# A change to a kernel

A Trainium2 kernel in raw Bass. Each change is traced through the code before it is run; then its result is given, and at the end why.

## The inputs

From the reference program:

~~~python
D_MODEL = 1024
BATCH = 1
SEQ = 256
DEPTH = 2
HEAD_DIM = 64
N_BRANCH = 4
BRANCH_WIDTH = D_MODEL // N_BRANCH
POOL_WINDOWS = (2, 4, 8, 16)
N_POOL_GROUPS = len(POOL_WINDOWS)
POOL_GROUP = BRANCH_WIDTH // N_POOL_GROUPS
CONV_K = 3
MOBA_HEADS = BRANCH_WIDTH // HEAD_DIM
MOBA_BLOCK = 256
MOBA_TOPK = 3
MOBA_Q_CHUNK = 64
FOX_HEADS = BRANCH_WIDTH // HEAD_DIM
FOX_Q_BLOCK = 128
D_FF = 4 * D_MODEL
ROPE_THETA = 500000.0
ROPE_DIM = HEAD_DIM // 4
ALPHA = (2 * DEPTH) ** 0.25
BETA = (8 * DEPTH) ** -0.25
LN_EPS = 1e-5
FORGET_BIAS_INIT = 2.0
IN_SPLIT_WIDTHS = (BRANCH_WIDTH,) * 10 + (FOX_HEADS, N_BRANCH * D_MODEL)
IN_WIDTH = 10 * BRANCH_WIDTH + FOX_HEADS + N_BRANCH * D_MODEL
FORGET_COL0 = 10 * BRANCH_WIDTH
GRID_W = 64
CTX_LEN = 256
DIFF_HEADS = 4
DIFF_V_DIM = 2 * HEAD_DIM
WIN_Q_HEADS = 8
WIN_KV_HEADS = 2
WINDOW = 128
WIN_BLOCK = 128
Q_BLOCK = 128
ROPE_BASE = 10000.0
DIFF_QK_W = DIFF_HEADS * 2 * HEAD_DIM
DIFF_VW = DIFF_HEADS * DIFF_V_DIM
N_GROUPS = 4
def setup_inputs(seed=0):
    out = dict(first_inputs(seed))
    for name, value in second_inputs(seed + 1).items():
        if name != "x":
            out[name + "_2"] = value
    return out
def setup_inputs(seed=0):
    import zlib
    import numpy as np
    out = dict(_drawn_inputs(seed))
    spreads = {}
    factors = {'pool_scale': 6.766,
     'b_up': 6.095,
     'ctx_2': 2.795,
     'attn_lambda_2': 45.306,
     'attn_subln_g_2': 35.561,
     'attn_sink_2': 8.0,
     'hy_conv_b_2': 8.0,
     'hy_ffn_b_2': 6.314,
     'hy_sin_freq_2': 8.0,
     'mod_b_2': 2.842}
    for name, (base, spread) in spreads.items():
        noise = np.random.default_rng([zlib.crc32(name.encode()), seed]).standard_normal(out[name].shape)
        drawn = base * np.exp(spread * noise) if base else spread * noise
        out[name] = jnp.asarray(drawn.astype(out[name].dtype))
    for name, factor in factors.items():
        out[name] = (out[name] * factor).astype(out[name].dtype)
    return out
~~~

## The kernel

This version passes the check below. Parts that the changes do not touch are left out, as marked.

~~~python
import itertools
import math
from contextlib import ExitStack
import numpy as np
import concourse.bass as bass
from concourse import mybir
F32 = mybir.dt.float32
I32 = mybir.dt.int32
ALU = mybir.AluOpType
ACT = mybir.ActivationFunctionType
AX = mybir.AxisListType
P = 128
D = 1024
N = 256
TT = N // P
KC = D // P
HD = 64
DFF = 4 * D
NE = 16
# ... lines 20 to 23 left out
SLOTS = 6
RING = 4096
# ... lines 26 to 43 left out
def offsets(table):
    at, out = 0, {}
# ... lines 46 to 120 left out
    for L in range(4):
# ... lines 122 to 126 left out
MOD_STEPS = modulation_steps()
FIRST_STEPS = 4
DOWN_BOTH = 5
def mod_slots():
    at, out = FIRST_STEPS, {}
    for l in range(2):
        beside = [("in", l, j) for j in range(13) if l or j >= 5] + [("up", l, j) for j in range(8)] \
            + [("dn", l, j) for j in range(7)]
        for key in beside:
            if at < len(MOD_STEPS):
                out[key] = at
                at += 1
    assert at == len(MOD_STEPS)
    return out
MOD_SLOTS = mod_slots()
def plan_pieces():
    out = []
    def step(key):
        if key in MOD_SLOTS:
            L, j, which = MOD_STEPS[MOD_SLOTS[key]]
            if which == "x":
                out.append(("ada", L, j))
    def add(*key):
# ... lines 150 to 158 stand in the diff
            out.append(("br", l, n))
            step(("in", l, 5 + 2 * n))
            add("in", l, 6 + 2 * n)
        out += [("wo", l, h) for h in range(2)]
# ... lines 163 to 166 left out
    for l in (2, 3):
        if l == 2:
            out += [("ain", 0, j) for j in range(5)] + [("hyc", 0, 0), ("wo", 2, 0), ("wo", 2, 1), ("ffo", 0, 0)]
            out += [("stage", 0, o) for o in range(2)]
# ... lines 171 to 173 left out
        while len(out) % SLOTS:
            out.append(None)
        out += [("moe", l, k) for k in range(SLOTS)]
    place, uses, pieces = {}, [0] * SLOTS, []
    for i, key in enumerate(out):
        s = i % SLOTS
        if key is not None:
            uses[s] += {"stage": 0, "ffo": 2}.get(key[0], 1)
            place[key] = (s, uses[s])
            pieces.append(key)
            if key[0] == "moe" and key[2] == SLOTS - 1:
                uses = [u + NE - 1 for u in uses]
    return pieces, place
def build(nc, a, out):
    pieces, place = plan_pieces()
    ctx = ExitStack()
    with ctx:
        def sb(name, shape, dt=F32):
            return ctx.enter_context(nc.sbuf_tensor(name, shape, dt))
        def sem(name):
            return ctx.enter_context(nc.semaphore(name))
        ring = sb("ring", [P, SLOTS, RING])
        small = sb("small", [P, SMALL_W])
        const = sb("const", [P, CONST_W])
        X = sb("X", [P, TT, D])
        XN = sb("XN", [P, TT, D])
        UT = sb("UT", [P, KC, N])
        lnrow = sb("lnrow", [P, 2, D])
        grow = sb("grow", [P, D])
        diag = sb("diag", [P, D])
        acc = sb("acc", [P, 2, 512])
        trig = sb("trig", [P, 2, N])
        modc = sb("modc", [P, 4, 48])
        modx = sb("modx", [P, 16])
        cact = sb("cact", [P, 24])
# ... lines 209 to 229 left out
        def view(at, *dims):
            n = math.prod(dims)
            assert at + n <= ART, (at, dims)
            v = arena[:, at:at + n]
            if len(dims) == 2:
                v = v.rearrange("p (a b) -> p a b", b=dims[1])
            if len(dims) == 3:
                v = v.rearrange("p (a b c) -> p a b c", b=dims[1], c=dims[2])
            return v
        def S(name, i=0, n=None):
            o, w = SMALL[name]
            return small[:, o + i:o + (w if n is None else i + n)]
        def C(name, i=0, n=None):
            o, w = CONST[name]
            return const[:, o + i:o + (w if n is None else i + n)]
        posi = view(0, N).bitcast(I32)
        share = view(1024, 2, 512)
        XW = view(0, TT, D)
        PR = view(0, 16, N)
        VV = view(4096, 2, TT, N)
        Y = view(5120, 8, N)
        SM1, P1, PT1 = view(7168, 2, 256), view(7680, 4, 256), view(8704, 2, 256)
        padA, padB = view(7168, 2, 272), view(7712, 2, 272)
        fg = view(9216, 4, N)
# ... lines 254 to 269 left out
        SY = view(8192, TT, D)
        DY = UT[:, :, :].rearrange("p (t c) n -> p t (c n)", t=TT)
# ... lines 272 to 274 left out
        squares, rms_diag = acc, diag
        rms8 = sb("rms8", [P, 2, 8])
        kspec = nc.dram_tensor("filter_spectra", (P, 2, RING), F32, kind="Internal").ap()
        ftm = acc
# ... lines 279 to 281 left out
        ACC = view(2048, TT, D)
# ... lines 283 to 292 left out
        PW = view(8682, TT, 2 * CAP)
        SW = view(8938, N)
        YS = view(9194, 512)
        flag = sb("flag", [P, 1], I32)
# ... lines 297 to 302 stand in the diff
        evicted = [sem(f"bank_evicted{i}") for i in range(BANKS + 2)]
        angle_ready = sem("angle_ready")
        trig_ready = sem("trig_ready")
        cact_ready = sem("cond_act_ready")
        acc_ready = sem("ada_sum_ready")
# ... lines 308 to 350 left out
        for L in (2, 3):
# ... lines 352 to 360 left out
        NPRO, NREST = 3, 4
        group_of, group_n, group_uses = {}, [0], [0] * (BANKS + 2)
        released = {}
        def piece(eng, key):
            s, use = place[key]
            eng.wait_ge(slot_full[s], 16 * use)
            return ring[:, s, :]
        def take(pe, name, hold=None):
            if hold is None:
                b = group_n[0] % BANKS
                group_n[0] += 1
            else:
                b = BANKS + hold
            if group_uses[b]:
                pe.wait_ge(evicted[b], group_uses[b])
            group_uses[b] += 1
            group_of[name] = (b, group_uses[b])
            return banks[:, b, :]
        def finish(ins, name):
            ins.then_inc(full[group_of[name][0]], 1)
        def filled(eng, name):
            b, use = group_of[name]
            eng.wait_ge(full[b], use)
            return banks[:, b, :]
        def emptied(ins, name):
            ins.then_inc(evicted[group_of[name][0]], 1)
        def wait_evicted(eng, name):
            b, use = group_of[name]
            eng.wait_ge(evicted[b], use)
        def release(key, name):
            b, use = group_of[name]
            released[key] = (full[b], use)
# ... lines 393 to 441 left out
        UNIT_BASE = {0: 0, 1: 16, 2: 32}
# ... lines 443 to 474 left out
            return OUT_SRC[L][:, k, t * P:t * P + P]
        block = ctx.enter_context(nc.Block())
        @block.tensor
        def _(pe):
# ... lines 479 to 485 stand in the diff
                    g = ("ada", L, j, which)
                    bank = take(pe, g, None if turning else n % 2)
                    pe.wait_ge(acc_ready, n + 1)
                    own = quarters(acc[:, n % 2, :]) if L >= 2 and 6 <= j < 10 else \
                        acc[:, n % 2, :].rearrange("p (q c) -> p q c", c=P)
                    for q in range(4):
                        x = mm(bank[:, q:q + 1], own[:, q, :], C("ones", 0, 1), True, True)
                    finish(x, g)
                    released[("ada", L, j)] = (acc_ready, n + 1)
                    summed[0] = n + 1
            def beside(*key, turning=False):
                if key in MOD_SLOTS:
                    modulation(MOD_SLOTS[key], turning)
            def gate_rows(L, i):
                for h in range(2):
                    g = ("rows", L, i, h)
                    bank = take(pe, g, h)
# ... lines 503 to 509 stand in the diff
                    for bank, c2 in groups:
                        for c in range(2):
                            k = 2 * c2 + c
                            chunk = quarters(src[:, t, k // 4 * 512:k // 4 * 512 + 512])[:, k % 4, :] if by4 else \
# ... lines 514 to 520 stand in the diff
            def turn_tile(name, src, t, ready, count):
                pe.wait_ge(ready, count)
                for h in range(2):
                    bank = take(pe, (name, t, h))
                    for c in range(4):
                        x = nc.tensor.transpose(bank[:, c * P:c * P + P], src[:, t, (4 * h + c) * P:(4 * h + c + 1) * P],
                                                C("ident"))
                    finish(x, (name, t, h))
            def pair_feature(g, w, col, src):
                bank = take(pe, g)
                for c in range(2):
                    for k in range(KC):
                        x = mm(bank[:, c * N:c * N + N], w[:, k, col + c * P:col + c * P + P], src[:, k, :],
                               k == 0, k == KC - 1)
                finish(x, g)
            def pair_tile(bank, name, w, col, t):
                for c in range(2):
                    for k in range(KC):
                        if c == 0 and k % 4 == 0:
                            wait_evicted(pe, (name, t, k // 4))
                        x = mm(bank[:, c * N + t * P:c * N + t * P + P], w[:, k, col + c * P:col + c * P + P],
                               UT[:, k, t * P:t * P + P], k == 0, k == KC - 1)
                return x
            def first_pieces(name, kind, l, src, ready, count):
                groups = [(kind, l, j, q) for j in range(2) for q in range(2)]
                held = []
# ... lines 547 to 563 left out
            def wview(key, cols=512):
                return piece(pe, key)[:, 0:8 * cols].rearrange("p (k n) -> p k n", n=cols)
            def attention(L, extra=None):
                us = numbered(L)
                for s, _, tr, pv in attention_steps(us):
# ... lines 569 to 586 left out
                    if pv is not None:
# ... lines 588 to 592 left out
                        p0, p1, col = u["at"]
# ... lines 594 to 615 left out
            def gated_branch(l, i):
                n, hf, dc = i // 8, i // 4 % 2, i % 4
                key = ("in", l, 5 + 2 * n + hf)
# ... lines 619 to 627 left out
                bank = take(pe, g)
                for k in range(KC):
                    mm(bank[:, 0:N], w[:, k, dc * P:dc * P + P], UT[:, k, :], k == 0, k == KC - 1)
# ... lines 631 to 633 left out
                finish(x, g)
                if dc == 3:
                    release(key, g)
                    beside(*key, turning=i < 16)
                    if hf == 1:
                        release(("br", l, n), g)
            def output_product(L):
                w = [wview(("wo", L, hf)) for hf in range(2)]
                for t in range(TT):
                    for hf in range(2):
                        g = ("wo", L, hf, t)
                        bank = take(pe, g)
                        for k in range(KC):
                            x = mm(bank, wo_lhs(L, k, t), w[hf][:, k, :], k == 0, k == KC - 1)
                        finish(x, g)
                for hf in range(2):
                    release(("wo", L, hf), ("wo", L, hf, 1))
# ... lines 651 to 662 stand in the diff
                        if (j, q) in ((3, 0), (4, 1)):
                            two_values(g, w, q * N, UT)
                        else:
                            pair_feature(g, w, q * N, UT)
                    release(("in", l, j), g)
                    beside("in", l, j)
                    if j == 2:
                        g = ("forget", l)
                        bank = take(pe, g)
                        wf = S(f"wforget{l}").rearrange("p (k n) -> p k n", n=4)
                        for k in range(KC):
# ... lines 674 to 679 stand in the diff
                            bank = take(pe, g)
                            x = mm(bank, C("perm1"), PR[:, 8 + 2 * n:10 + 2 * n, :], True, True)
                            finish(x, g)
                g = ("pool", l)
                bank = take(pe, g)
                pe.wait_ge(pool_ready, l + 1)
                wp = S(f"wpool{l}").rearrange("p (c d) -> p c d", d=HD)
# ... lines 687 to 689 left out
                finish(x, g)
# ... lines 691 to 739 left out
            def mixture(L):
# ... lines 741 to 779 left out
                def slot(s, more):
                    _, use = place[("moe", L, s)]
                    pe.wait_ge(slot_full[s], 16 * use + more)
# ... lines 783 to 865 left out
            def scores(two):
                held = [take(pe, ("s",) + u["name"]) for u in two]
# ... lines 868 to 873 left out
            def filter_group(kind, o, hf, i, n):
# ... lines 875 to 877 left out
                if kind == "ff":
                    ffo = piece(pe, ("ffo", 0, 0))
# ... lines 880 to 902 left out
            def weigh_pair(p, two):
# ... lines 904 to 910 left out
                for t in range(4):
                    for m, u in enumerate(todo):
                        p0, p1, col = u["at"]
# ... lines 914 to 1031 left out
            def hyena_block():
# ... lines 1033 to 1042 left out
                for o in range(2):
# ... lines 1044 to 1067 left out
                    for c2 in range(4):
                        if c2 % 2 == 0:
                            pe.wait_ge(spec_ready, 4 * o + c2 + 2)
# ... lines 1071 to 1093 left out
        def _(act):
            steps = [0]
            def link(ins):
                steps[0] += 1
                ins.then_inc(act_step, 1)
                act.wait_ge(act_step, steps[0])
            A = nc.scalar.activation
            def modulate(name, dst, L, shift, cols=None):
                cols = modc[:, L, :] if cols is None else cols
                for c2 in (0, 1):
                    bank = filled(act, (name, c2))
                    for c in range(2):
                        k = 2 * c2 + c
                        x = A(dst[:, k, :], bank[:, c * N:c * N + N], ACT.Identity,
                              bias=cols[:, shift + k:shift + k + 1], scale=cols[:, shift + 8 + k:shift + 9 + k])
                    emptied(x, (name, c2))
            def modulate_tile(name, L, shift, t, halves):
                for h in halves:
                    bank = filled(act, (name, t, h))
                    for c in range(4):
                        k = 4 * h + c
                        x = A(UT[:, k, t * P:t * P + P], bank[:, c * P:c * P + P], ACT.Identity,
                              bias=modc[:, L, shift + k:shift + k + 1], scale=modc[:, L, shift + 8 + k:shift + 9 + k])
                    emptied(x, (name, t, h))
            def gate_rows(L, i, scale=1.0):
                if 2 * L + i:
                    act.wait_ge(x_ready, 2 * (2 * L + i))
# ... lines 1121 to 1133 stand in the diff
                    norms[0] += 1
                    act.wait_ge(var_ready, norms[0])
                    A(std[:, t:t + 1], mv[:, t, 1:2], ACT.Sqrt, bias=C("eps")).then_inc(std_ready, 1)
            def biased(g, dst, b0):
                bank = filled(act, g)
                for c in range(2):
                    x = A(dst[:, c, :], bank[:, c * N:c * N + N], ACT.Identity, bias=b0[:, c:c + 1])
                emptied(x, g)
            def copied(g, dst):
                emptied(A(dst, filled(act, g), ACT.Copy), g)
            def attention(L, extra=None):
                us = numbered(L)
                sm, pr, pt = attention_tiles(L)
                for _, e, tr, _ in attention_steps(us):
                    if e is not None:
# ... lines 1149 to 1152 left out
                        col = UNIT_BASE[L] + n
                        x = A(pr[:, prob_slot(L, u), 0:nk], src, ACT.Exp, bias=smax[:, col:col + 1],
                              accum_out=ssum[:, col:col + 1])
# ... lines 1156 to 1158 left out
                    if tr is not None:
                        u = us[tr]
                        bank = filled(act, ("t",) + u["name"])
                        emptied(A(pt[:, u["turn"] % 2, 0:u["nk"]], bank[:, 0:u["nk"]], ACT.Copy), ("t",) + u["name"])
                    if e is not None and extra is not None:
                        extra(e)
            def gate(l, i):
# ... lines 1166 to 1171 left out
                A(gs[:, i % 2, :], bank[:, 0:N], ACT.Tanh, bias=bhalf[:, 32 * l + i:32 * l + i + 1], scale=0.5)\
                    .then_inc(gate_ready, 1)
            def forget_softplus(l):
                bank = filled(act, ("forget", l))
                x = A(fg[0:4, 0, :], bank[0:4, 0:N], ACT.Identity, bias=S(f"bforget{l}")[0:4, :])
                emptied(x, ("forget", l))
                wait_evicted(act, ("forget", l))
                link(A(fg[0:4, 1, :], fg[0:4, 0, :], ACT.Abs))
                link(A(fg[0:4, 1, :], fg[0:4, 1, :], ACT.Exp, scale=-1.0))
                A(fg[0:4, 1, :], fg[0:4, 1, :], ACT.Ln, bias=C("ones", 0, 1)[0:4, :]).then_inc(softplus_ready, 1)
# ... lines 1182 to 1191 stand in the diff
                biased(("in", l, 0, 0), PR[:, 0:2], b[:, 0:2])
                biased(("in", l, 0, 1), PR[:, 2:4], b[:, 2:4])
                biased(("in", l, 1, 0), PR[:, 4:6], b[:, 4:6])
                biased(("in", l, 1, 1), PR[:, 6:8], b[:, 6:8])
                biased(("in", l, 2, 1), PR[:, 10:12], b[:, 10:12])
                forget_softplus(l)
                copied(("in", l, 3, 0), VV[:, 0, :, :].rearrange("p t n -> p (t n)"))
                biased(("in", l, 4, 0), PR[:, 14:16], b[:, 16:18])
                copied(("in", l, 4, 1), VV[:, 1, :, :].rearrange("p t n -> p (t n)"))
                bank = filled(act, ("pool", l))
                for c in range(2):
                    x = A(Y[:, c, :], bank[:, c * N:c * N + N], ACT.Copy, scale=S(f"pscale{l}", c, 1))
                emptied(x, ("pool", l))
                attention(l, lambda s: gate(l, s))
                for m in range(2):
# ... lines 1207 to 1209 left out
                    for c in range(2):
                        x = A(Y[:, 4 + 2 * m + c, :], bank[:, c * N:c * N + N], ACT.Identity, bias=bv[:, c:c + 1])
# ... lines 1212 to 1216 left out
                wait_evicted(act, ("ada", l, 9, "x"))
# ... lines 1218 to 1220 left out
                for i in range(16):
# ... lines 1222 to 1225 left out
                    for c in range(2):
                        x = A(rt[:, i % 2, c * N:c * N + N], bank[:, c * N:c * N + N], ACT.Relu,
                              bias=S(f"bup{l}", 2 * i + c, 1))
                    emptied(x, g)
                gate_rows(l, 1)
                if l == 0:
                    norm_std(0, 0)
                    wait_evicted(act, ("ada", 1, 3, "x"))
# ... lines 1234 to 1238 left out
            def mixture(L):
                act.wait_ge(rlog_ready, L - 1)
                A(rt_small[:, 2:4, :], rt_small[:, 0:2, :], ACT.Exp).then_inc(rexp_ready, 1)
# ... lines 1242 to 1245 left out
                def grouped():
                    def evict(name, e, dst, func=ACT.Copy):
# ... lines 1248 to 1252 left out
                        A(dst, src, func).then_inc(m["g_evicted"][b], 1)
# ... lines 1254 to 1258 left out
                def dense():
                    with act.Fori(0, NE) as e:
                        for gi in range(8):
                            b, r = gi % BANKS, gi // BANKS
                            act.wait_ge(m["d_full"][b], 1 + r + e * 2)
                            A(sg[:, b, :], banks[:, b, 0:N], ACT.Silu).then_inc(m["d_silu"], 1)
# ... lines 1265 to 1269 left out
            def exponents(u):
                n = u["n"]
                col = UNIT_BASE[2] + n
                act.wait_ge(max_ready, col + 1)
# ... lines 1274 to 1279 left out
            def spectrum(kind, o, hf, kt, n):
                if kind == "spec":
                    at = 2048 * n + 1024 * kt + 512 * hf
# ... lines 1283 to 1286 left out
            def sine(i):
                act.wait_ge(sine_arg, i + 1)
                r, dst = (HD, hid[:, 0, :]) if i < 2 else (P, hid_sum)
                A(dst[0:r], hid[0:r, 1, :], ACT.Sin).then_inc(sine_done, 1)
            def attention_block():
                act.wait_ge(x_ready, 2 * 4)
                act.dma_start(XN[:, :, :], a["ctx_2"].rearrange("b (t p) d -> p (b t) d", p=P)).then_inc(ctx_loaded, 16)
                wait_evicted(act, ("ada", 2, 9, "x"))
# ... lines 1295 to 1335 left out
            def hyena_block():
                wait_evicted(act, ("ada", 3, 9, "x"))
# ... lines 1338 to 1345 left out
            A(cact[:, :], small[:, 0:24], ACT.Silu).then_inc(cact_ready, 1)
            for l in range(2):
                link(A(bhalf[:, 32 * l:32 * l + 32], S(f"bgate{l}"), ACT.Copy, scale=0.5))
# ... lines 1349 to 1351 left out
            modulate(("m", 2), UT, 2, 24)
# ... lines 1353 to 1355 left out
            modulate(("m", 3), UT, 3, 24)
# ... lines 1357 to 1359 left out
        def _(dve):
            steps = [0]
            V = nc.vector
            def link(ins):
                steps[0] += 1
                ins.then_inc(dve_step, 1)
                dve.wait_ge(dve_step, steps[0])
            def reduced(x, t):
                link(V.tensor_scalar(t, x, 1.0 / (2 * math.pi), MAGIC, ALU.mult, ALU.add))
                link(V.tensor_scalar(t, t, MAGIC, None, ALU.subtract))
# ... lines 1370 to 1376 stand in the diff
                    g = ("ada", L, j, which)
                    dst = modc[:, L, 4 * j:4 * j + 4] if which == "x" else modx[:, 4 * j:4 * j + 4]
                    one = 1.0 if j in (2, 3, 8, 9) else 0.0
# ... lines 1380 to 1402 stand in the diff
                L, j, which = MOD_STEPS[n]
                if part == 0:
                    mod_evict(n - 1)
                w = piece(dve, ("ada", L, j)).rearrange("p (k n) -> p k n", n=512)
                c0 = 0 if L < 2 else 8 if which == "x" else 16
                dst = acc[:, n % 2, :]
                for k in (2 * part, 2 * part + 1):
                    if k == 0:
                        x = V.tensor_scalar(dst, w[:, 0, :], cact[:, c0:c0 + 1], None, ALU.mult)
                    else:
                        x = V.scalar_tensor_tensor(out=dst, in0=w[:, k, :], scalar=cact[:, c0 + k:c0 + k + 1],
# ... lines 1414 to 1416 left out
                    else:
                        x.then_inc(acc_ready, 1)
            def beside(*key, flush=None):
                if key in MOD_SLOTS:
                    if flush == "first":
                        mod_evict(MOD_SLOTS[key])
                    mod_step(MOD_SLOTS[key])
                    if flush == "last":
                        mod_evict(MOD_SLOTS[key])
            def gate_diag(L, i):
                c0 = 16 + 24 * i
                wait_evicted(dve, ("ada", L, 5 + 6 * i, "x"))
                if 2 * L + i:
                    wait_evicted(dve, ("rows",) + ((L, 0) if i else (L - 1, 1)) + (1,))
# ... lines 1431 to 1459 left out
            def finish_tiles(name, gate, tmp, k, plain=None):
                wait_evicted(dve, ("rows",) + gate + (1,))
# ... lines 1462 to 1473 left out
            def modulate(name, dst, L, shift, cols=None):
                cols = modc[:, L, :] if cols is None else cols
                for c2 in (2, 3):
                    bank = filled(dve, (name, c2))
                    for c in range(2):
                        k = 2 * c2 + c
                        x = V.tensor_scalar(dst[:, k, :], bank[:, c * N:c * N + N], cols[:, shift + 8 + k:shift + 9 + k],
                                            cols[:, shift + k:shift + k + 1], ALU.mult, ALU.add)
                    emptied(x, (name, c2))
# ... lines 1483 to 1505 left out
            def attention(L, extra=None):
                us = numbered(L)
                sm, pr, _ = attention_tiles(L)
                for s in range(len(us) + 1):
                    if s < len(us):
                        u = us[s]
                        n, nk, g = u["n"], u["nk"], ("s",) + u["name"]
                        col = smax[:, UNIT_BASE[L] + n:UNIT_BASE[L] + n + 1]
                        bank = filled(dve, g)
                        if u["mask"] is None:
                            V.tensor_reduce(col, bank[:, 0:nk], AX.X, ALU.max, negate=True).then_inc(max_ready, 1)
                        else:
                            emptied(V.tensor_tensor_reduce(out=sm[:, n % 2, 0:nk], in0=bank[:, 0:nk], in1=u["mask"],
                                                           scale=1.0, scalar=-3e38, op0=ALU.add, op1=ALU.max,
# ... lines 1520 to 1566 left out
            def forget_bias(l):
# ... lines 1568 to 1570 left out
                for h in range(4):
                    g = ("cumrow", l, h // 2)
                    bank = filled(dve, g)
                    for i in range(TT):
                        nk = P * (i + 1)
                        o = h % 2 * N
                        x = V.scalar_tensor_tensor(out=fmask[:, h, P * i:P * i + nk], in0=bank[:, o:o + nk],
                                                   scalar=cumcol[:, 4 * i + h:4 * i + h + 1],
                                                   in1=C("cmask", P * (1 - i), nk), op0=ALU.add, op1=ALU.add)
# ... lines 1580 to 1582 left out
            def rotary_angles():
                dve.wait_ge(rest_loaded, 16 * NREST)
                link(V.tensor_scalar(trig[:, 1, :], posi[:, :], C("invf"), None, ALU.mult))
                link(reduced(trig[:, 1, :], trig[:, 0, :]))
                link(V.tensor_scalar(trig[:, 0, :], trig[:, 1, :], math.pi / 2, None, ALU.add))
                link(V.tensor_scalar(acc[:, 0, 0:N], trig[:, 0, :], math.pi, -2 * math.pi, ALU.is_gt, ALU.mult))
                link(V.tensor_tensor(trig[:, 0, :], trig[:, 0, :], acc[:, 0, 0:N], ALU.add))
                V.tensor_scalar(trig[:, 0, :], trig[:, 0, :], PI, -PI, ALU.min, ALU.max).then_inc(angle_ready, 1)
            def block_one(l):
                if l == 0:
# ... lines 1593 to 1602 stand in the diff
                    modulate_tile(("u", l), l, 0, 1, 1)
                b = S(f"bin{l}")
                def query(g, dst, b0):
                    bank = filled(dve, g)
                    for c in range(2):
# ... lines 1608 to 1619 left out
                cw = S(f"convw{l}")
# ... lines 1621 to 1651 left out
                wait_evicted(dve, ("ada", l, 9, "x"))
# ... lines 1653 to 1672 left out
            def router(L):
# ... lines 1674 to 1697 left out
                at = 0
# ... lines 1699 to 1724 left out
                V.tensor_scalar(flag[:, :], most, float(CAP), None, ALU.is_le).then_inc(flag_ready, 1)
# ... lines 1726 to 1731 left out
                scale, shift = (expert_columns(L, o) for o in (32, 24))
                link(V.tensor_tensor(XE, bank, scale, ALU.mult))
                emptied(V.tensor_tensor(XE, XE, shift, ALU.add), ("x0", L))
            def mixture(L):
# ... lines 1736 to 1795 left out
                wait_evicted(dve, ("rows", L, 1, 1))
# ... lines 1797 to 1816 left out
            def largest(p, m, u, two):
                n, g = u["n"], ("s",) + u["name"]
                col = smax[:, UNIT_BASE[2] + n:UNIT_BASE[2] + n + 1]
                bank = filled(dve, g)
                if u["mask"] is None:
                    V.tensor_reduce(col, bank, AX.X, ALU.max, negate=True).then_inc(max_ready, 1)
# ... lines 1823 to 1829 left out
                V.tensor_scalar(col, col, u["sink"], -1.0, ALU.max, ALU.mult).then_inc(max_ready, 1)
            def kernel_part(g, decay):
                _, o, hf, t, n = g
# ... lines 1833 to 1860 left out
            def rms_diagonal(b):
                if b == 0:
                    wait_evicted(dve, ("rms", 0))
                    wait_evicted(dve, ("rows", 2, 0, 1))
# ... lines 1865 to 1939 left out
            def hyena_block():
# ... lines 1941 to 1961 left out
                for o in range(2):
# ... lines 1963 to 1981 left out
                    for c2 in range(4):
# ... lines 1983 to 1995 left out
                        dve.wait_ge(z_ready, 8 * o + 2 * c2 + 2)
# ... lines 1997 to 2010 left out
        def _(pool):
            steps = [0]
            G = nc.gpsimd
            def link(ins):
                steps[0] += 1
                ins.then_inc(pool_step, 1)
                pool.wait_ge(pool_step, steps[0])
# ... lines 2018 to 2028 left out
            def windows(l):
# ... lines 2030 to 2035 left out
                lo, hi, both = slice(0, HD), slice(HD, P), slice(0, P)
                for dst, src, r, c, shift in ((padB, padA, both, 0, 1), (padB, padA, both, 1, 1), (padA, padB, hi, 0, 2),
                                              (padA, padB, both, 1, 2), (padB, padA, both, 1, 4), (padA, padB, hi, 1, 8)):
                    link(G.tensor_tensor(dst[r, c, 16:], src[r, c, 16:], src[r, c, 16 - shift:16 - shift + N], ALU.add))
                rc = C("rcnt").rearrange("p (c n) -> p c n", n=N)
# ... lines 2041 to 2048 left out
            pool.wait_ge(rest_loaded, 16 * NREST)
# ... lines 2050 to 2055 left out
        def _(sp):
            rows = lambda w: w.rearrange("(k p) n -> p k n", p=P)
            sp.dma_start(small[:, :], a["small"]).then_inc(loaded, 16)
            sp.dma_start(const[:, 0:CONST_FIRST], a["const"][:, 0:CONST_FIRST]).then_inc(loaded, 16)
            sp.dma_start(X[:, :, :], a["x"].rearrange("b (t p) d -> p (b t) d", p=P)).then_inc(loaded, 16)
# ... lines 2061 to 2066 stand in the diff
                    skip = 4 if j >= 5 else 0
                    return rows(a["w_in"][l])[:, :, j * 512 + skip:j * 512 + skip + 512]
                if kind == "br":
                    return rows(a["w_branch"][l, j])
                if kind == "wo":
                    return cols(a["w_o"][l] if l < 2 else a["attn_w_out_2"][0] if l == 2 else a["hy_w_out_2"][0], j)
                if kind == "up":
                    return cols(a["w_up"][l], j)
                if kind == "dn":
                    return rows(a["w_down"][l][j * 512:j * 512 + 512])
                if kind == "ain":
                    return cols(a["attn_w_in_2"][0], j, 512 if j < 4 else 256)
                if kind == "hin":
                    return cols(a["hy_w_in_2"][0], j)
                if kind == "hyc":
                    return a["hyc"]
                if kind == "spec":
# ... lines 2084 to 2089 left out
            def load_expert(L, k, e):
                dst = ring[:, k, :].rearrange("p (a k n) -> p a k n", a=1, n=D)
                sp.dma_start(dst, expert(L, k)[:, bass.ds(e, 1)]).then_inc(slot_full[k], 16)
            def other_experts(L):
                m = moe[L]
                sp.wait_ge(flag_ready, L - 1)
                fits = sp.value_load(flag[0:1, 0:1], min_val=0, max_val=1)
                with sp.If(fits == 1):
                    with sp.Fori(1, NE) as e:
                        for k, name in enumerate(readers):
                            if name is None:
                                sp.wait_ge(m["half_read"], k // 2 - 1 + e * 2)
                            else:
                                b, i = SPOT[name]
                                sp.wait_ge(m["g_full"][b], 1 + i - FILLS[b] + e * FILLS[b])
                            load_expert(L, k, e)
                with sp.Else():
                    with sp.Fori(1, NE) as e:
                        for k in range(SLOTS):
                            b, r = last[k] % BANKS, last[k] // BANKS
                            sp.wait_ge(m["d_full"][b], r - 1 + e * 2)
                            load_expert(L, k, e)
            def store_spectrum(o):
                for hf in range(2):
                    for n in range(2):
                        wait_evicted(sp, ("spec", o, hf, 1, n))
                sp.dma_start(kspec[:, o], ring[:, place[("stage", 0, o)][0], :]).then_inc(kstored, 16)
            occupant = {}
# ... lines 2118 to 2124 stand in the diff
                    sp.dma_start(rbias[:, :], a["router_bias_2"].partition_broadcast(P)).then_inc(rest_loaded, 16)
                if key in (("moe", 2, 0), ("moe", 2, 2)):
                    store_spectrum(j // 2)
                if s in occupant and kind != "stage":
                    sp.wait_ge(*released[occupant[s]])
                occupant[s] = key
                if kind == "stage":
                    released[key] = (kstored, 16 * j + 16)
                    continue
                if kind == "ffo":
                    for dr in range(2):
                        sp.dma_start(ring[dr * HD:dr * HD + HD, s, 0:2 * D],
                                     a["hy_ffn_w_out_2"][0][:, dr * 2 * D:dr * 2 * D + 2 * D]).then_inc(slot_full[s], 16)
                    continue
                if kind == "spec":
                    sp.wait_ge(kstored, 16 * j + 16)
                if kind == "moe":
                    dst = ring[:, s, :].rearrange("p (k n) -> p k n", n=D)
                    sp.dma_start(dst, expert(l, j)[:, 0]).then_inc(slot_full[s], 16)
                    if j == SLOTS - 1:
                        other_experts(l)
                        for k in range(SLOTS):
                            released[("moe", l, k)] = (mixture_read, l - 1)
                    continue
                src = source(kind, l, j)
                n = math.prod(src.shape[1:])
# ... lines 2151 to 2156 stand in the diff
            sp.wait_ge(stored, 16)
def pack(inputs, np):
    def col(v):
        return v.reshape(-1, P).T
    parts = {"c": col(inputs["c"][0]), "c2": col(inputs["c_2"][0]), "cctx": col(inputs["c_ctx_2"])}
    for l in range(2):
        parts[f"bada{l}"] = col(inputs["b_ada"][l])
        b = col(inputs["mod_b_2"][l]).copy()
# ... lines 2165 to 2167 left out
        parts[f"bin{l}"] = col(b[:2560])
        parts[f"bforget{l}"] = b[2560:2564].reshape(4, 1)
        parts[f"bgate{l}"] = col(b[2564:])
        parts[f"pscale{l}"] = col(inputs["pool_scale"][l])
        parts[f"convw{l}"] = col(inputs["conv_w"][l].reshape(-1))
        parts[f"wpool{l}"] = inputs["w_pool"][l].reshape(2, P, HD).transpose(1, 0, 2).reshape(P, 2 * HD)
        parts[f"bup{l}"] = col(inputs["b_up"][l])
# ... lines 2175 to 2177 left out
    parts["hyconvw"] = col(inputs["hy_conv_w_2"][0].reshape(-1))
# ... lines 2179 to 2214 left out
~~~

## The check

Each version is built for the chip and then run in the instruction-level simulator with its race detector on. The run must end, and the outputs must be finite and agree with the reference within bounds. A version can fail by a data race, a semaphore race, a deadlock, NaN or inf, wrong values, a read of memory that it has not written, or a refusal by the build. The simulator fills memory that was never written with NaN and refuses most reads of bytes that still belong to an earlier tile. The race detector takes semaphore waits and drains, with what follows from them, as order. Queue order serves between TensorE's matmuls and transposes, except in the row-tile case below; on another engine it does not order a compute instruction's write after an earlier compute instruction's read, whatever the distance. It also counts as data races, when nothing orders them, two engines on one PSUM bank and 32-partition quadrant, reads included; two matmuls from different row tiles of one tiling mode into one bank and quadrant; and two Pool instructions in which different Q7 cores both read or both write the same 16 partitions, the cores being counted from each operand's start partition. A wait on an engine's compute instruction covers its earlier compute instructions. Most reads of SBUF or PSUM bytes last written under another tensor's name are refused, padding included.

## Change 1, to the kernel above

~~~diff
--- before.py
+++ after.py
@@ -150,9 +150,11 @@
         out.append(key)
         step(key)
     for n in range(FIRST_STEPS):
-        out.append(("ada",) + MOD_STEPS[n][:2])
+        out.append(("ada", 0, n))
+        if n < 2:
+            out.append(("in", 0, n))
     for l in range(2):
-        for j in range(5):
+        for j in range(0 if l else 2, 5):
             add("in", l, j)
         for n in range(4):
             out.append(("in", l, 5 + 2 * n))
@@ -297,6 +299,7 @@
         loaded = sem("first_inputs_loaded")
         rest_loaded = sem("other_constants_loaded")
         share_ready = sem("first_share_ready")
+        quarter_ready = sem("first_quarter_ready")
         slot_full = [sem(f"slot_full{i}") for i in range(SLOTS)]
         dn_read = sem("down_piece_read")
         full = [sem(f"bank_full{i}") for i in range(BANKS + 2)]
@@ -479,7 +482,19 @@
             pe.wait_ge(loaded, 16 * NPRO)
             def mm(o, lhs, rhs, start, stop):
                 return nc.tensor.matmul(o, lhs, rhs, start=start, stop=stop)
-            summed = [0]
+            summed = [FIRST_STEPS]
+            def first_modulation(n):
+                w = piece(pe, ("ada", 0, n)).rearrange("p (k q c) -> p k q c", q=4, c=P)
+                g = ("ada", 0, n, "x")
+                bank = take(pe, g, n % 2)
+                for q in range(4):
+                    for k in (KC - 2, KC - 1):
+                        mm(bank[:, q:q + 1], w[:, k, q, :], cact[:, k:k + 1], q == 0 and k == KC - 2, False)
+                pe.wait_ge(acc_ready, n + 1)
+                for q in range(4):
+                    x = mm(bank[:, q:q + 1], acc[:, n % 2, q * P:q * P + P], C("ones", 0, 1), False, True)
+                finish(x, g)
+                release(("ada", 0, n), g)
             def modulation(until, turning=False):
                 for n in range(summed[0], until):
                     L, j, which = MOD_STEPS[n]
@@ -503,7 +518,7 @@
                     pe.wait_ge(diag_ready, 2 * L + i + 1)
                     finish(mm(bank, C("ones"), diag[:, h * 512:h * 512 + 512], True, True), g)
             def turn(name, src, ready=None, count=0, by4=False):
-                groups = [(take(pe, (name, c2)), c2) for c2 in range(KC // 2)]
+                groups = [(take(pe, name + (c2,) if name[0] == "u" else (name, c2)), c2) for c2 in range(KC // 2)]
                 for t in range(TT):
                     if ready is not None:
                         pe.wait_ge(ready, count + t + 1)
@@ -514,7 +529,7 @@
                                 src[:, t, k * P:k * P + P]
                             x = nc.tensor.transpose(bank[:, c * N + t * P:c * N + t * P + P], chunk, C("ident"))
                         if t == TT - 1:
-                            finish(x, (name, c2))
+                            finish(x, name + (c2,) if name[0] == "u" else (name, c2))
             def turn_evicted(name):
                 wait_evicted(pe, (name, 1))
                 wait_evicted(pe, (name, 3))
@@ -651,12 +666,38 @@
             def block_one(l):
                 if l == 0:
                     turn(("u", l), XN, xn_ready, 4 * l)
-                    modulation(FIRST_STEPS)
-                    turn_evicted(("u", l))
-                    pe.wait_ge(rest_loaded, 16 * NREST)
+                    groups = [("in", 0, j, q) for j in range(2) for q in range(2)]
+                    held = {}
+                    def part(n, i):
+                        g = groups[i]
+                        if n == 0:
+                            held[g] = take(pe, g)
+                        pe.wait_ge(quarter_ready, 2 * n + 2)
+                        w, col = wview(g[0:3]), g[3] * N
+                        for c in range(2):
+                            for k in (2 * n, 2 * n + 1):
+                                x = mm(held[g][:, c * N:c * N + N], w[:, k, col + c * P:col + c * P + P], UT[:, k, :],
+                                       k + c == 0, k == KC - 1)
+                        if n == 3:
+                            finish(x, g)
+                            if g[3]:
+                                release(g[0:3], g)
+                    first_modulation(0)
+                    for i in (0, 1):
+                        part(0, i)
+                    first_modulation(1)
+                    for n, i in ((1, 0), (1, 1), (0, 2), (0, 3), (1, 2), (1, 3)):
+                        part(n, i)
+                    first_modulation(2)
+                    for i in range(3):
+                        part(2, i)
+                    first_modulation(3)
+                    part(2, 3)
+                    for i in range(4):
+                        part(3, i)
                 else:
                     first_pieces(("u", l), "in", l, XN, xn_ready, 4 * l + 2)
-                for j in range(2 * l, 5):
+                for j in range(2, 5):
                     w = wview(("in", l, j))
                     for q in range(2):
                         g = ("in", l, j, q)
@@ -674,6 +715,7 @@
                             x = mm(bank[0:4, 0:N], wf[:, k, :], UT[:, k, :], k == 0, k == KC - 1)
                         finish(x, g)
                     if j == 3:
+                        pe.wait_ge(rest_loaded, 16 * NREST)
                         for n, (jj, qq) in enumerate(((2, 0), (2, 1))):
                             wait_evicted(pe, ("in", l, jj, qq))
                             g = ("rope", l, n)
@@ -1121,13 +1163,16 @@
                 for h in range(2):
                     g = ("rows", L, i, h)
                     emptied(A(grow[:, h * 512:h * 512 + 512], filled(act, g), ACT.Copy, scale=scale), g)
-            def first_shares():
-                for n in range(FIRST_STEPS):
-                    L, j, _ = MOD_STEPS[n]
-                    w = piece(act, ("ada", L, j)).rearrange("p (k n) -> p k n", n=512)
-                    if n >= 2:
-                        act.wait_ge(acc_ready, n - 1)
-                    A(share[:, n % 2, :], w[:, KC - 1, :], ACT.Copy, scale=cact[:, KC - 1:KC]).then_inc(share_ready, 1)
+            def first_share(n):
+                w = piece(act, ("ada", 0, n)).rearrange("p (k n) -> p k n", n=512)
+                if n >= 2:
+                    act.wait_ge(acc_ready, n - 1)
+                A(share[:, n % 2, :], w[:, KC - 3, :], ACT.Copy, scale=cact[:, KC - 3:KC - 2]).then_inc(share_ready, 1)
+            def first_quarter(n):
+                wait_evicted(act, ("ada", 0, n, "x"))
+                k = 2 * n
+                A(UT[:, k, :], UT[:, k, :], ACT.Identity, bias=modc[:, 0, k:k + 1], scale=modc[:, 0, 8 + k:9 + k])\
+                    .then_inc(quarter_ready, 1)
             norms = [0]
             def norm_std(*tiles):
                 for t in tiles:
@@ -1182,10 +1227,14 @@
             def block_one(l):
                 if l == 0:
                     norm_std(0, 1)
-                    first_shares()
-                    act.wait_ge(rest_loaded, 16 * NREST)
-                    wait_evicted(act, ("ada", l, 3, "x"))
-                    modulate(("u", l), UT, l, 0)
+                    first_share(0)
+                    for c2 in range(KC // 2):
+                        copied(("u", 0, c2), UT[:, 2 * c2:2 * c2 + 2, :].rearrange("p c n -> p (c n)"))
+                    wait_evicted(act, ("u", 0, 3))
+                    for n in range(FIRST_STEPS):
+                        if n:
+                            first_share(n)
+                        first_quarter(n)
                     act.wait_ge(angle_ready, 1)
                     A(trig[:, :, :], trig[:, :, :], ACT.Sin).then_inc(trig_ready, 1)
                 b = S(f"bin{l}")
@@ -1370,7 +1419,7 @@
                 for part in TWO_PI:
                     link(V.scalar_tensor_tensor(out=x, in0=t, scalar=-part, in1=x, op0=ALU.mult, op1=ALU.add))
                 return V.tensor_scalar(x, x, PI, -PI, ALU.min, ALU.max)
-            evicted_steps = [0]
+            evicted_steps = [FIRST_STEPS]
             def mod_evict(until):
                 for n in range(evicted_steps[0], until):
                     L, j, which = MOD_STEPS[n]
@@ -1380,23 +1429,41 @@
                     emptied(V.scalar_tensor_tensor(out=dst, in0=filled(dve, g)[:, 0:4], scalar=one,
                                                    in1=S(f"bada{L}", 4 * j, 4), op0=ALU.add, op1=ALU.add), g)
                     evicted_steps[0] = n + 1
+            def first_quarter(n):
+                w = piece(dve, ("ada", 0, n)).rearrange("p (k n) -> p k n", n=512)
+                dst = acc[:, n % 2, :]
+                dve.wait_ge(share_ready, n + 1)
+                link(V.scalar_tensor_tensor(out=dst, in0=w[:, 0, :], scalar=cact[:, 0:1], in1=share[:, n % 2, :],
+                                            op0=ALU.mult, op1=ALU.add))
+                for k in range(1, KC - 3):
+                    x = V.scalar_tensor_tensor(out=dst, in0=w[:, k, :], scalar=cact[:, k:k + 1], in1=dst,
+                                               op0=ALU.mult, op1=ALU.add)
+                    if k < KC - 4:
+                        link(x)
+                x.then_inc(acc_ready, 1)
+                g = ("ada", 0, n, "x")
+                bank = filled(dve, g)
+                for i in range(2):
+                    at = 8 * i + 2 * n
+                    x = V.scalar_tensor_tensor(out=modc[:, 0, at:at + 2], in0=bank[:, 2 * i:2 * i + 2], scalar=float(i),
+                                               in1=S("bada0", at, 2), op0=ALU.add, op1=ALU.add)
+                emptied(x, g)
+                wait_evicted(dve, g)
+                wait_evicted(dve, ("u", 0, n))
+                k = 2 * n + 1
+                V.tensor_scalar(UT[:, k, :], UT[:, k, :], modc[:, 0, 8 + k:9 + k], modc[:, 0, k:k + 1], ALU.mult, ALU.add)\
+                    .then_inc(quarter_ready, 1)
             def mod_step(n):
                 mod_evict(n - 1)
                 L, j, which = MOD_STEPS[n]
                 w = piece(dve, ("ada", L, j)).rearrange("p (k n) -> p k n", n=512)
                 c0 = 0 if L < 2 else 8 if which == "x" else 16
                 dst = acc[:, n % 2, :]
-                own = KC - 1 if n < FIRST_STEPS else KC
-                if n < FIRST_STEPS:
-                    dve.wait_ge(share_ready, n + 1)
-                    link(V.scalar_tensor_tensor(out=dst, in0=w[:, 0, :], scalar=cact[:, c0:c0 + 1], in1=share[:, n % 2, :],
-                                                op0=ALU.mult, op1=ALU.add))
-                else:
-                    link(V.tensor_scalar(dst, w[:, 0, :], cact[:, c0:c0 + 1], None, ALU.mult))
-                for k in range(1, own):
+                link(V.tensor_scalar(dst, w[:, 0, :], cact[:, c0:c0 + 1], None, ALU.mult))
+                for k in range(1, KC):
                     x = V.scalar_tensor_tensor(out=dst, in0=w[:, k, :], scalar=cact[:, c0 + k:c0 + k + 1],
                                                in1=dst, op0=ALU.mult, op1=ALU.add)
-                    if k < own - 1:
+                    if k < KC - 1:
                         link(x)
                 x.then_inc(acc_ready, 1)
             def mod_part(n, part):
@@ -1593,10 +1660,7 @@
                     for t in range(TT):
                         norm_plain(t, XN)
                     for n in range(FIRST_STEPS):
-                        mod_step(n)
-                    mod_evict(FIRST_STEPS)
-                    wait_evicted(dve, ("ada", l, 3, "x"))
-                    modulate(("u", l), UT, l, 0)
+                        first_quarter(n)
                     rotary_angles()
                 else:
                     wait_evicted(dve, ("ada", l, 3, "x"))
@@ -2061,6 +2125,8 @@
             def cols(w, j, n=512):
                 return rows(w)[:, :, j * 512:j * 512 + n]
             def source(kind, l, j):
+                if kind == "ada" and l == 0 and j < FIRST_STEPS:
+                    return rows(a["w_ada"][0])[:, :, 0:2 * D].rearrange("p k (s n) -> p k s n", s=2)[:, :, :, j * N:j * N + N]
                 if kind == "ada":
                     return cols(a["w_ada"][l] if l < 2 else a["mod_w_2"][l - 2], j)
                 if kind == "in":
@@ -2118,7 +2184,7 @@
             for key in pieces:
                 kind, l, j = key
                 s, use = place[key]
-                if key == ("in", 0, 0):
+                if key == ("in", 0, 2):
                     sp.dma_start(const[:, CONST_FIRST:], a["const"][:, CONST_FIRST:]).then_inc(rest_loaded, 16)
                     sp.dma_start(posi[:, :], a["positions"][0].partition_broadcast(P)).then_inc(rest_loaded, 16)
                     sp.dma_start(sinkb[:, :], a["attn_sink_2"][0].partition_broadcast(P)).then_inc(rest_loaded, 16)
@@ -2151,6 +2217,11 @@
                 dst = ring[0:src.shape[0], s, 0:n]
                 if len(src.shape) == 3:
                     dst = dst.rearrange("p (k n) -> p k n", n=src.shape[2])
+                if len(src.shape) == 4:
+                    for k in range(KC):
+                        x = sp.dma_start(dst[:, 512 * k:512 * k + 512].rearrange("p (s n) -> p s n", s=2), src[:, k])
+                        x.then_inc(slot_full[s], 16)
+                    continue
                 sp.dma_start(dst, src).then_inc(slot_full[s], 16)
             sp.wait_ge(x_ready, 16)
             sp.dma_start(out.rearrange("b (t p) d -> p (b t) d", p=P), X[:, :, :]).then_inc(stored, 16)
~~~

### Trace

**Step 1. The hunks in order.**
- `plan_pieces`: the first pieces become ada0, in0, ada1, in1, ada2, ada3; the later `in` loop for l=0 starts at 2.
- New semaphore `quarter_ready`.
- PE: `summed = [FIRST_STEPS]`; `first_modulation(n)` uses hold bank n%2, `cact`, `acc`, ring slots.
- `turn`: group names for "u" become `name + (c2,)`.
- PE `block_one(0)`: `part` spreads four `in` groups over quarters; `turn_evicted`, `modulation(FIRST_STEPS)` and the `rest_loaded` wait are gone, and the last returns at j == 3.
- ACT: `first_share`, `first_quarter`, raw copies of u into `UT`.
- DVE: `evicted_steps = [FIRST_STEPS]`, `first_quarter`, a simpler `mod_step`.
- SP: a 4-D `source` for the first ada pieces, the constants' load moved to ("in",0,2), and a branch with eight `dma_start` calls on `slot_full[s]`.

**Step 2. Slots.** With SLOTS = 6: ada0→s0, in0→s1, ada1→s2, in1→s3, ada2→s4, ada3→s5, all use 1. Then ("in",0,2)→s0, use 2. The load into s0 waits `released[("ada",0,0)]`, set by `release` to the ada group's full bank. That matmul group follows `acc_ready` 1, which follows DVE's reads, which follow `share_ready` 1 from ACT's read. All three readers are covered.

**Step 3. New source shape.** `rows(a["w_ada"][0])[:, :, 0:2*D]` is [128, 8, 2048]; split with s=2 it is [128, 8, 2, 1024]; the slice gives [128, 8, 2, 256]. So `len(src.shape)` is 4 and n = 8·2·256 = 4096 = RING. Each `src[:, k]` is [128, 2, 256] and its destination has the same shape. Columns 0..255 are shift features of quarter j and 256..511 scale features. The layout matches `modc[:, 0, 8*i + 2*n]`.

**Step 4. PE quarter products.** Does `start` on one column spoil another? In `first_modulation` only q=0, k=6 starts; q=1..3 find cleared bits and overwrite, then add k=7. In `part`, `k + c == 0` starts only c=0, k=0; c=1's columns overwrite on cleared bits. The Trainium skill's PSUM page describes this form: `first_mm` only on the first matmul in the bank and quadrant, with disjoint columns. The sum covers k 6, 7 on PE, k 5 on ACT, and k 0..4 on DVE. All eight rows are counted once.

**Step 5. Is `cact` written before PE reads it?** PE's new matmuls read `cact` before `acc_ready`. `turn` first waits `xn_ready`; those norms depend on `std_ready`, from ACT activations issued after the `cact` write. A wait on an engine's compute instruction covers its earlier compute instructions. The norm body is partly unseen, but `norm_std` shows the ACT side.

**Step 6. `quarter_ready`.** ACT and DVE both increment it, and PE waits 2n+2. Can DVE reach quarter n+1 before ACT's quarter n? DVE waits `share_ready` n+2, which ACT issues after its quarter n. Can ACT run ahead? Its quarter n+1 waits the eviction of ada n+1, which DVE issues after its own quarter n. Values 2, 4, 6, 8 are therefore each met by one set of increments.

**Step 7. UT and modc.** ACT copies u into `UT`; it waits `("u",0,3)` evicted before its own in-place update, and DVE waits `("u",0,n)` before reading 2n+1. Both wait the ada eviction before reading `modc`. In the changed u groups, the renamed tuples ("u",0,c2) agree between `take`, `finish` and `copied`.

**Step 8. Banks and cycles.** u takes banks 0..3, the four `in` groups 4, 5, 0, 1; banks 0 and 1 wait ACT's u copies. Hold bank 0 for ada2 waits ada0's eviction, which DVE gives in its quarter 0. PE order fm0, parts, fm1: the parts need only quarter 0 of ACT and DVE, both possible after fm0; fm1 waits `acc_ready` 2, for which DVE needs `share_ready` 2. Middle trip: fm2 needs `acc_ready` 3, DVE needs `share_ready` 3, ACT waits `acc_ready` 1 for n=2. Last: part(3,3) needs `quarter_ready` 8. No cycle appears.

**Step 9. Do the ada slot counts match the eight increments?** The loader runs
`for k in range(KC):` … `x.then_inc(slot_full[s], 16)`,
so one ada piece raises `slot_full[0]` by 8·16 = 128. The plan counts
`uses[s] += {"stage": 0, "ffo": 2}.get(key[0], 1)`,
so ada0 adds 1 and `place[("ada",0,0)]` = (0, 1). `piece` waits `16 * use` = 16. Compare `ffo`: two DMAs, two uses, wait 32 from a fresh slot. No printed line gives ada a count of 8, and the plan's counting and `piece` are both printed in full.

**Step 10. Consequence at the first use.** The eight loads are issued back to back without a wait. ACT's `first_share(0)` waits `slot_full[0] >= 16` and reads `w[:, 5, :]`, written by the sixth DMA. DVE and PE wait for the same 16 and read k 0..4 and k 6, 7. The Trainium skill's DMA page says each DMA's 16 increments come from up to sixteen engines that finish independently, and two DMAs in flight on one semaphore can fill each other's count. So 16 can be met by many mixtures of increments from eight DMAs, and even the first DMA need not have landed. Nothing orders chunk 5's write before ACT's read.

**Step 11. Later uses.** ("in",0,2) in s0 waits 32, while the eight ada DMAs alone carry 128. The wait passes before the load is issued, so PE can read old modulation weights. Slots 2, 4 and 5 share this fault; s1 and s3 begin with `in` pieces and keep correct counts.

**Step 12. Could timing hide it?** ACT does the norms first, so some chunks may have landed by the time it waits. Order is judged from semaphores, so elapsed time does not close it. The moved `rest_loaded` load is waited at j == 3 by PE before `perm1` and by DVE in `rotary_angles`; that is not where trouble starts.

**Step 13. Weighing.** The row count of step 4 and `quarter_ready` hold. The mismatch of 128 increments against a wait of 16 is certain on every schedule. It is met first at the wait itself, which different DMAs' increments can satisfy; the data race on the ring chunks, or a read of unlanded bytes, follows from the same wait. The forecast is a semaphore race on `slot_full`, with a data race as the next candidate.

Verdict before the run: it fails with a semaphore race (chance of passing: 3 in 100).

### Result

The version failed with a semaphore race.

~~~text
SemaphoreRace: Activation (I-5365) waits for semaphore $104 slot_full0 >= 16, which can be met by SP (I-10138) (incremented it to 16) and also by SP (I-10145) (incremented it to 128): on hardware the wait may pass after either.
~~~

## Why change 1 failed

Another version passed the same check. Against the failing version (the hunks that bear on the fault; 7 others are left out):

~~~diff
--- before.py
+++ after.py
@@ -180,7 +180,7 @@
     for i, key in enumerate(out):
         s = i % SLOTS
         if key is not None:
-            uses[s] += {"stage": 0, "ffo": 2}.get(key[0], 1)
+            uses[s] += 2 if key[0] == "ffo" or key[0:2] == ("ada", 0) and key[2] < FIRST_STEPS else key[0] != "stage"
             place[key] = (s, uses[s])
             pieces.append(key)
             if key[0] == "moe" and key[2] == SLOTS - 1:
@@ -2125,8 +2126,6 @@
             def cols(w, j, n=512):
                 return rows(w)[:, :, j * 512:j * 512 + n]
             def source(kind, l, j):
-                if kind == "ada" and l == 0 and j < FIRST_STEPS:
-                    return rows(a["w_ada"][0])[:, :, 0:2 * D].rearrange("p k (s n) -> p k s n", s=2)[:, :, :, j * N:j * N + N]
                 if kind == "ada":
                     return cols(a["w_ada"][l] if l < 2 else a["mod_w_2"][l - 2], j)
                 if kind == "in":
@@ -2202,6 +2201,12 @@
                         sp.dma_start(ring[dr * HD:dr * HD + HD, s, 0:2 * D],
                                      a["hy_ffn_w_out_2"][0][:, dr * 2 * D:dr * 2 * D + 2 * D]).then_inc(slot_full[s], 16)
                     continue
+                if kind == "ada" and l == 0 and j < FIRST_STEPS:
+                    both = ring[:, s, :].rearrange("p (k i n) -> p k i n", i=2, n=N)
+                    for i in range(2):
+                        sp.dma_start(both[:, :, i, :], rows(a["w_ada"][0])[:, :, i * D + j * N:i * D + j * N + N])\
+                            .then_inc(slot_full[s], 16)
+                    continue
                 if kind == "spec":
                     sp.wait_ge(kstored, 16 * j + 16)
                 if kind == "moe":
@@ -2217,11 +2222,6 @@
                 dst = ring[0:src.shape[0], s, 0:n]
                 if len(src.shape) == 3:
                     dst = dst.rearrange("p (k n) -> p k n", n=src.shape[2])
-                if len(src.shape) == 4:
-                    for k in range(KC):
-                        x = sp.dma_start(dst[:, 512 * k:512 * k + 512].rearrange("p (s n) -> p s n", s=2), src[:, k])
-                        x.then_inc(slot_full[s], 16)
-                    continue
                 sp.dma_start(dst, src).then_inc(slot_full[s], 16)
             sp.wait_ge(x_ready, 16)
             sp.dma_start(out.rearrange("b (t p) d -> p (b t) d", p=P), X[:, :, :]).then_inc(stored, 16)
~~~

The message names `slot_full0`, a wait for 16, and increments to 16 and to 128. The branch `for k in range(KC):` issues eight `sp.dma_start` calls for `("ada", 0, 0)`, each ending in `x.then_inc(slot_full[s], 16)`: 8·16 = 128. I-10138 and I-10145 are likely the first and the eighth.

`uses[s] += {"stage": 0, "ffo": 2}.get(key[0], 1)` still counts one use, so `eng.wait_ge(slot_full[s], 16 * use)` asks for 16. The Activation wait is likely `piece(act, ("ada", 0, n))` in `first_share(0)`. In the passing kernel one `sp.dma_start(dst, src)` per ada piece matched that count.

The repair issues two DMAs (`for i in range(2):`), adds 2 uses for these pieces, and drops the 4-D `source` and the eight-way loop. The wait is then 32, the total of everything issued to that slot by then, and `("in", 0, 2)` waits 48 = 32 + 16. That cures the fault.

The deciding rule is the message's. The DMA page of the Trainium skill backs it: increments of DMAs in flight on one semaphore mix, and only the full count means landed. A chip would be harmed: the sixth chunk, read by the share, can be stale (not run).

The trace in hindsight. The forecast was right, by the real cause. Step 9 decided it: 8·16 = 128 raised against a wait of 16, the two numbers of the message.

Recounted: slots s0 to s5 for the first six pieces, row length 4096, rows 0 to 4, 5 and 6 to 7 for DVE, ACT and PE, `quarter_ready` 2, 4, 6, 8.

Step 8 rests on `BANKS` being 6, which is left out. Step 5 rests partly on the unseen norm body.

Step 11's second fault, a wait of 32 already passed by 128, is absent from the passing version, where that wait is 48. The result does not settle the bank and cycle doubts of steps 4 and 8 for the failing version.

To carry over. When one ring load is split into several DMAs on the slot's semaphore, recount the wait of that piece and of every later occupant: the wait must equal the sum of all increments up to and including that piece's own, and any increment it does not count must be ordered after the wait or after the increments it counts.
